# A change to a kernel

A Trainium2 kernel in raw Bass. Each change is traced through the code before it is run; then its result is given, and at the end why.

## The inputs

From the reference program:

~~~python
D_MODEL = 1024
BATCH = 1
SEQ = 256
DEPTH = 2
N_A_LAYERS = DEPTH // 2
N_B_LAYERS = DEPTH - N_A_LAYERS
LRU_WIDTH = D_MODEL
LRU_HEADS = 8
LRU_BLOCK = LRU_WIDTH // LRU_HEADS
CONV_WIDTH = 4
LRU_C = 8.0
ATTN_HEADS = 16
ATTN_HEAD_DIM = 64
ATTN_WIDTH = ATTN_HEADS * ATTN_HEAD_DIM
Q_BLOCK = 128
PEER_HEADS = 8
PEER_NKEYS = 128
PEER_EXPERTS = PEER_NKEYS * PEER_NKEYS
PEER_TOPK = 16
PEER_QDIM = 256
PEER_HALF = PEER_QDIM // 2
PEER_CHUNK = 128
PLE_DIM = 256
EPS = 1e-6
DEPTH_2 = 1
D_ATTN = D_MODEL // 2
HEAD_DIM_A = 64
N_HEADS_A = D_ATTN // HEAD_DIM_A
DILATED_PAIRS = ((128, 1), (512, 4), (2048, 16))
D_REC = D_MODEL - D_ATTN
HGRN_EXPAND = 128
N_HEADS_R = D_REC // HGRN_EXPAND
HEAD_DIM_R = D_REC // N_HEADS_R
HGRN_CHUNK = 32
D_FORGET = N_HEADS_R * HGRN_EXPAND
D_IN = 3 * D_ATTN + 2 * D_FORGET + 2 * D_REC
N_EXPERTS = 32
TOP_K = 4
D_FF = D_MODEL
SWIGLU_LIMIT = 7.0
SWIGLU_ALPHA = 1.702
MOE_BLOCK = 128
_drawn_inputs = setup_inputs
def setup_inputs(seed=0):
    out = dict(first_inputs(seed))
    for name, value in second_inputs(seed + 1).items():
        if name != "x":
            out[name + "_2"] = value
    return out
def setup_inputs(seed=0):
    import zlib
    import numpy as np
    out = dict(_drawn_inputs(seed))
    spreads = {}
    factors = {'a_b_r': 5.425,
     'a_b_i': 5.209,
     'norm_ffn': 2.799,
     'norm_ple': 4.641,
     'hgrn_lb_2': 3.028,
     'hgrn_norm_w_2': 2.674,
     'g_post_ffn_2': 3.97,
     'b_router_2': 2.669,
     'b_gu_2': 8.0,
     'b_down_2': 8.0}
    for name, (base, spread) in spreads.items():
        noise = np.random.default_rng([zlib.crc32(name.encode()), seed]).standard_normal(out[name].shape)
        drawn = base * np.exp(spread * noise) if base else spread * noise
        out[name] = __import__('jax').numpy.asarray(drawn.astype(out[name].dtype))
    for name, factor in factors.items():
        out[name] = (out[name] * factor).astype(out[name].dtype)
    return out
~~~

## The kernel

This version passes the check below. Parts that the changes do not touch are left out, as marked.

~~~python
from contextlib import ExitStack
import numpy as np
import concourse.bass as bass
from concourse import mybir
F32 = mybir.dt.float32
F32R = mybir.dt.float32r
U32 = mybir.dt.uint32
I32 = mybir.dt.int32
ALU = mybir.AluOpType
ACT = mybir.ActivationFunctionType
AX = mybir.AxisListType
P = 128
T = 256
TT = T // P
D = 1024
KC = D // P
EPS = 1e-6
HEADS = 16
PH = 8
NK = 128
TOPK = 16
E2 = 32
DIL_HEADS = 8
REC_HEADS = 4
CHUNK = 32
RING = 2
SLOT = 4096
ROWS = 12
ROW = 2 * D
PAIRS = PH * TT
X_BANK, OUT_BANK = (4, 2), (6, 0)
PICKS = PAIRS * TOPK
BATCH = 4
DIAGS = 8
NEG = -3.0e38
SC = 0.125
STREAM = (
# ... lines 38 to 45 left out
CAP = 64
BLOCKS = E2 + T * 4 // CAP
HALVES = 12
def stream_plan():
    first, ends, engine, nth = {}, [], [], []
    count = {"A": 0, "D": 0}
    for stage, slots, who in STREAM:
        first[stage] = len(ends)
        for s in range(slots):
            for e in (who[s] if isinstance(who, tuple) else who):
                count[e] += 1
                engine.append(e)
                nth.append(count[e])
            ends.append(len(engine))
    return first, ends, engine, nth
VECS = ("norm_mix0", "norm_mix1", "kv_norm", "norm_ffn0", "norm_ffn1", "norm_ple0", "norm_ple1", "final_norm",
# ... lines 62 to 64 left out
V = {n: i for i, n in enumerate(VECS)}
C_MASK, C_TRI, C_ONES, C_NEG, C_CNT, C_REC, C_RESET = 0, 384, 512, 640, 1024, 1408, 1536
C_IOTA32, C_ECOL, C_END = 1792, 1824, 1832
def constant_tables():
# ... lines 69 to 71 left out
    strict = (k < q).astype(np.float32)
    mask = np.concatenate([strict, one, strict], 1)
    tri = (k > q).astype(np.float32)
    def count(q0, k0):
        d = (q0 + k) - (k0 + q)
        n = ((d >= 0) & (d <= 128)).astype(np.float32)
        n += ((d >= 0) & (d % 4 == 0) & (d <= 512))
        n += ((d >= 0) & (d % 16 == 0) & (d <= 2048))
        return n.astype(np.float32)
# ... lines 81 to 83 left out
    reset = np.tile((np.arange(T) % CHUNK != 0).astype(np.float32), (P, 1))
    iota = np.tile(np.arange(32, dtype=np.float32), (P, 1))
    small = np.concatenate([np.eye(P, dtype=np.float32), np.tile(np.arange(P, dtype=np.float32), (P, 1))], 1)
    ecol = np.tile(np.arange(P, dtype=np.float32)[:, None], (1, 8))
# ... lines 88 to 90 left out
def build(nc, d):
    FIRST, ENDS, TILE_ENGINE, TILE_NTH = stream_plan()
    def tile0(stage):
        s = FIRST[stage]
        return ENDS[s - 1] if s else 0
    with ExitStack() as ctx:
        def sb(name, shape, dt=F32):
            return ctx.enter_context(nc.sbuf_tensor(name, shape, dt))
        def sem(name):
            return ctx.enter_context(nc.semaphore(name))
        ring = sb("ring", [P, RING, SLOT])
        big = sb("big", [P, 32768])
        def region(at, *shape):
            n = int(np.prod(shape))
            v = big[:, at:at + n]
            if len(shape) == 2:
                return v.rearrange("p (a b) -> p a b", a=shape[0])
            if len(shape) == 3:
                return v.rearrange("p (a b c) -> p a b c", a=shape[0], b=shape[1])
            return v
# ... lines 111 to 113 left out
        ident = small[:, 0:P]
# ... lines 115 to 138 left out
        psum = ctx.enter_context(nc.psum_tensor("psum", [P, 8, 512], F32))
        def V8(name):
            return vecs[:, V[name], :]
        hs = region(0, TT, D)
# ... lines 143 to 204 left out
        G = region(11680, TT, E2)
# ... lines 206 to 208 left out
        nb = region(11888, BLOCKS)
        nth = region(11936, BLOCKS)
        rs = region(11984, BLOCKS)
        sel = region(12032, BLOCKS)
        rankB = region(12080, TT, BLOCKS)
        blocks = region(12176, 1).bitcast(I32)
        cell = region(12177, 1).bitcast(I32)
        experts_of = region(12184, 64).bitcast(I32)
        S = region(14144, TT, CAP)
        E = region(14272, CAP)
        bgu = region(14336, 2 * D)
        row2 = region(16384, D)
        Y = region(16384, 512)
        SGT = region(16896, T)
        SG = region(17152, TT, 2, CAP)
        xgT = region(17408, KC, CAP)
        actT = region(17920, 4, P)
        g1 = region(18432, 512)
        sig = region(18944, 512)
        lin = region(19456, 512)
        act_sb = region(19968, 512)
        rankT = region(20480, T)
        gT = region(20736, T)
        GB = region(20992, TT, BLOCKS)
# ... lines 233 to 263 left out
        moe_loaded, logits_done, gexp2_in, gexp2_out, g_ready, gT_done, gT_ready, bd_done, act_ready, sig_ready = [
            sem(f"moe_{n}") for n in ("loaded", "logits", "exp_in", "exp_out", "gates", "gates_turned", "gatesT",
                                      "bias_out", "act", "sigmoid")]
        w_loaded = [sem(f"moe_w{i}") for i in range(HALVES)]
        w_free, cell_ready, cell_seen, cell_taken, first_ready = [sem(f"moe_{n}") for n in (
            "w_free", "expert_ready", "expert_seen", "expert_taken", "first_onehot")]
        nb_ready, start_done, sel_ready, table_done, bgu_zero = [sem(f"moe_{n}") for n in (
            "nblocks", "starts", "selection", "table", "bias_zero")]
        gate_up_done, gate_taken, gather_done, x_taken, S_ready, SG_ready, E_ready = [sem(f"moe_{n}") for n in (
            "gate_up", "gate_taken", "gather_done", "x_taken", "onehot", "gates_onehot", "bias_onehot")]
        turn_done, actT_taken, actT_taken2, sgt_done, sgt_taken, out_taken, moe_done = [sem(f"moe_{n}") for n in (
            "act_turned", "act_taken", "act_taken2", "sg_turned", "sg_taken", "out_taken", "done")]
        member_ready, ranks_done = sem("moe_member"), sem("moe_ranks")
        y_ready, out_stored = sem("y_ready"), sem("out_stored")
        block = ctx.enter_context(nc.Block())
        @block.sync
        def _(sp):
            sp.dma_start(h[:], d["x"][0].rearrange("(a p) d -> p a d", p=P)).then_inc(x_loaded, 16)
            def half(n, f, src, words=SLOT):
                at = f * words // 2
                sp.dma_start(ring[:, n % RING, at:at + words // 2], src[:, at:at + words // 2]).then_inc(
                    loaded[2 * (n % RING) + f], 16)
            def load(n, src, words=SLOT):
                b = n - RING
                for f in range(2):
                    if b >= 0 and f == 0:
                        sp.wait_ge(tile_done, ENDS[b])
                    half(n, f, src, words)
            def plain(stage, w):
                for s in range(w.shape[0]):
                    load(FIRST[stage] + s, w[s])
            def peer(l):
                plain(f"peer_q{l}", d["peer_wq"][l])
                plain(f"ple_gate{l}", d["ple_gate"][l])
                load(FIRST[f"ple_proj{l}"], d["ple_proj"][l], words=2 * D)
            plain("a_in", d["a_in"])
            load(FIRST["a_gates"], d["a_gates"], words=16 * P)
            sp.dma_start(keys[:], d["keys"][0]).then_inc(keys_loaded, 16)
            plain("ada", d["ada"][0:6])
            plain("a_out", d["a_out"])
# ... lines 304 to 306 left out
            plain("ada_more", d["ada"][6:12])
            sp.wait_ge(tile_done, ENDS[FIRST["peer_q0"] + 3])
            sp.dma_start(keys[:], d["keys"][1]).then_inc(keys_loaded, 16)
            plain("bo", d["bo"])
            peer(1)
            plain("mix_in", d["mix_in"])
            plain("mix_out", d["mix_out"])
            w = d["moe"]
            sp.wait_ge(tile_done, ENDS[FIRST["mix_out"]])
            for r in range(2):
                sp.dma_start(wring[r], w[0, r]).then_inc(w_loaded[r], 16)
            sp.wait_ge(tile_done, ENDS[FIRST["mix_out"] + 1])
            for r in range(2, HALVES):
                sp.dma_start(wring[r], w[0, r]).then_inc(w_loaded[r], 16)
            sp.wait_ge(cell_ready, 1)
            n = sp.value_load(blocks[0:1, 0:1], min_val=E2, max_val=BLOCKS - 1)
            with sp.Fori(0, n - 1) as i:
                sp.wait_ge(cell_ready, i + 1)
                sp.sem_inc(cell_seen, 1)
                e = sp.value_load(cell[0:1, 0:1], min_val=0, max_val=E2 - 1)
                sp.drain().then_inc(cell_taken, 1)
                for r in range(HALVES):
                    sp.wait_ge(w_free, i * HALVES + (r + 1))
                    sp.dma_start(wring[r], w[e, r]).then_inc(w_loaded[r], 16)
            sp.sem_inc(cell_taken, 2)
            sp.wait_ge(y_ready, TT)
            sp.dma_start(d["out"][0].rearrange("(a p) d -> p a d", p=P), hs).then_inc(out_stored, 16)
            sp.wait_ge(out_stored, 16)
        @block.tensor
        def _(pe):
            def slot_in(n, extra=0, halves=(0, 1)):
                for f in halves:
                    pe.wait_ge(loaded[2 * (n % RING) + f], extra + 16 * (n // RING + 1))
                return ring[:, n % RING, :]
            def bank_free(m):
                if m >= 3:
                    pe.wait_ge(act_took if TILE_ENGINE[m - 3] == "A" else dve_took, TILE_NTH[m - 3])
            def features(stage, s, rhs, free=bank_free, extra=0, n=None):
                n = FIRST[stage] + s if n is None else n
                w = slot_in(n, extra).rearrange("p (k f) -> p k f", k=KC)
                m = ENDS[n - 1] if n else 0
                for t in range(2):
                    free(m + t)
                    for f in range(2):
                        c = (2 * t + f) * P
                        for k in range(KC):
                            mm = pe.matmul(psum[:, (m + t) % 3, f * T:(f + 1) * T], w[:, k, c:c + P], rhs[:, k, :],
                                           start=(k == 0), stop=(k == KC - 1))
                    mm.then_inc(tile_done, 1)
            def tokens(stage, s, lhs, free=bank_free, extra=0, n=None):
                n = FIRST[stage] + s if n is None else n
                w = slot_in(n, extra).rearrange("p (k f) -> p k f", k=KC)
                m = ENDS[n] - 2
                for t in range(TT):
                    free(m + t)
                    for k in range(KC):
                        mm = pe.matmul(psum[:, (m + t) % 3, :], lhs[:, k, t * P:(t + 1) * P], w[:, k, :],
                                       start=(k == 0), stop=(k == KC - 1))
                    mm.then_inc(tile_done, 1)
            def turn(i, src=hs):
                pe.wait_ge(hs_ready, 2 * (i + 1))
                for b in range(4):
                    for k in range(2):
                        for t in range(TT):
                            c = (2 * b + k) * P
                            mm = pe.transpose(psum[:, 4 + b, k * T + t * P:k * T + (t + 1) * P],
                                              src[:, t, c:c + P], ident)
                    mm.then_inc(turned, 1)
            def ada_slot(s):
                return FIRST["ada"] + s if s < 6 else FIRST["ada_more"] + s - 6
            def condition(s):
                n = ada_slot(s)
                m = ENDS[n] - 1
                bank_free(m)
                for k in range(KC):
                    if k % 4 == 0:
                        w = slot_in(n, halves=(k // 4,)).rearrange("p (k f) -> p k f", k=KC)
                    g = slice(32 * (k % 4), 32 * (k % 4) + 32)
                    mm = pe.matmul(psum[g, m % 3, :], cond[:, k, :], w[:, k, :], start=(k < 4), stop=(k >= 4),
                                   skip_group_check=True)
                mm.then_inc(tile_done, 1)
            def turn_condition(s):
                pe.wait_ge(act_took if s < 6 else dve_took, TILE_NTH[ENDS[ada_slot(s)] - 1])
                for j in range(4):
                    mm = pe.matmul(psum[:, 3, 4 * s + j:4 * s + j + 1], mod_rows[:, s % 2, j * P:(j + 1) * P], unit[:],
                                   start=True, stop=True)
                mm.then_inc(mod_turned, 1)
# ... lines 394 to 421 left out
                def turn_back(t):
                    for k in range(KC):
                        mm = pe.transpose(psum[:, X_BANK[t] + k // 4, (k % 4) * P:(k % 4 + 1) * P],
                                          xT[:, k, t * P:(t + 1) * P], ident)
                    mm.then_inc(x_back, 1)
                def mix_rows(n):
                    t, at = n // (PICKS // TT), n % (PICKS // TT)
                    pe.wait_ge(gdiag_ready, PICKS * l + n + 1)
                    for c in range(2):
                        mm = pe.matmul(psum[:, OUT_BANK[t] + c, :], gdiag[:, n % DIAGS, :],
                                       uv[(PICKS * l + n) % ROWS][:, D + c * 512:D + (c + 1) * 512],
                                       start=(at == 0), stop=(at == PICKS // TT - 1), skip_group_check=True)
                    mm.then_inc(v_done, 1)
# ... lines 435 to 527 left out
            def spread(i):
                pe.wait_ge(diag_ready, i + 1)
                for k in range(KC):
                    mm = pe.matmul(psum[:, 4 + k // 4, (k % 4) * P:(k % 4 + 1) * P], late[:, C_ONES:C_ONES + P],
                                   diag[:, k, :], start=True, stop=True)
                mm.then_inc(row_done, 1)
# ... lines 534 to 540 left out
            def dil_scores(a):
                if a >= 2:
                    pe.wait_ge(da_in, a - 1)
                r = slice(64 * (a % 2), 64 * (a % 2) + 64)
                z = psum[:, 4 + a % 2, 0:384]
                pe.matmul(z[:, 0:128], qaT[r, a // 2, 0:128], kaT[r, a // 2, 0:128], start=True, stop=True)
                pe.matmul(z[:, 128:384], qaT[r, a // 2, 128:256], kaT[r, a // 2, :], start=True, stop=True,
                          ).then_inc(da_done, 1)
# ... lines 549 to 608 left out
            spread(2)
            spread(3)
            pe.wait_ge(xT_ready, 40)
            pe.wait_ge(moe_loaded, 64)
            for t in range(TT):
                for k in range(KC):
                    pe.matmul(psum[:, 3, t * E2:(t + 1) * E2], xT[:, k, t * P:(t + 1) * P], wr[:, k, :],
# ... lines 616 to 629 left out
            mm.then_inc(gT_done, 1)
            pe.wait_ge(nb_ready, 1)
            for t in range(TT):
                pe.transpose(psum[0:E2, 6, t * P:(t + 1) * P], rank[:, t, :], ident)
            pe.matmul(psum[0:E2, 5, 64:64 + BLOCKS], strict[0:E2, 0:E2], nb[0:E2, :], start=True, stop=True)
            pe.matmul(psum[0:1, 5, 128:129], ones[0:E2, 0:1], nb[0:E2, 0:1], start=True, stop=True).then_inc(start_done, 1)
            pe.wait_ge(sel_ready, 1)
            for t in range(TT):
                o = psum[:, 7, t * BLOCKS:(t + 1) * BLOCKS]
# ... lines 639 to 641 left out
                          start=True, stop=True)
            pe.matmul(psum[0:1, 7, 4 * BLOCKS:5 * BLOCKS], late[0:E2, C_ECOL:C_ECOL + 1], sel[0:E2, :],
                      start=True, stop=True).then_inc(table_done, 1)
            def gather():
                for k in range(KC):
                    for t in range(TT):
                        mm = pe.matmul(psum[:, 2, k * CAP:(k + 1) * CAP], hs[:, t, k * P:(k + 1) * P],
                                       S[:, t, :], start=(t == 0), stop=(t == TT - 1))
                mm.then_inc(gather_done, 1)
            def scatter(stop):
                for t in range(TT):
                    for c in range(2):
                        r = slice(CAP * c, CAP * (c + 1))
                        mm = pe.matmul(psum[:, 4 + 2 * t + c, :], SGT[r, t * P:(t + 1) * P], Y[r, :],
                                       start=False, stop=stop, skip_group_check=True)
                return mm
            pe.wait_ge(first_ready, 1)
            gather()
            for t in range(TT):
                for c in range(2):
                    pe.matmul(psum[:, 4 + 2 * t + c, :], gT[0:E2, t * P:(t + 1) * P],
                              bdn[0:E2, c * 512:(c + 1) * 512], start=True, stop=False, skip_group_check=True)
            n = pe.value_load(blocks[0:1, 0:1], min_val=E2, max_val=BLOCKS - 1)
            with pe.Fori(0, n) as i:
                pe.wait_ge(E_ready, i + 1)
                pe.wait_ge(x_taken, i + 1)
                pe.wait_ge(sgt_taken, i + 1)
                for b in range(2):
                    for c in range(2):
                        pe.matmul(psum[CAP * c:CAP * (c + 1), b, :], E, bgu[:, (2 * b + c) * 512:(2 * b + c + 1) * 512],
                                  start=True, stop=False, skip_group_check=True)
                for k in range(KC):
                    pe.wait_ge(w_loaded[k], i * 16 + 16)
                    for b in range(2):
                        for c in range(2):
                            mm = pe.matmul(psum[CAP * c:CAP * (c + 1), b, :], xgT[:, k, :],
                                           wring[k][:, (2 * b + c) * 512:(2 * b + c + 1) * 512],
                                           start=False, stop=(k == KC - 1), skip_group_check=True)
                        if b == 0 and k == KC - 1:
                            mm.then_inc(gate_up_done, 1)
                    mm.then_inc(w_free, 1)
                pe.wait_ge(out_taken, i + 1)
                scatter(False)
                pe.wait_ge(S_ready, i + 1)
                gather()
                pe.wait_ge(act_ready, i + 1)
                for c in range(4):
                    mm = pe.transpose(psum[:, 3 - 3 * (c // 2), (c % 2) * P:(c % 2 + 1) * P], act_sb[:, c * P:(c + 1) * P], ident)
                    if c % 2:
                        mm.then_inc(turn_done, 1)
                pe.wait_ge(SG_ready, i + 1)
                for t in range(TT):
                    mm = pe.transpose(psum[:, 1, t * P:(t + 1) * P], SG[:, t].rearrange("p a b -> p (a b)"), ident)
                mm.then_inc(sgt_done, 1)
                pe.wait_ge(x_taken, i + 2)
                for j in range(4):
                    pe.wait_ge(w_loaded[8 + j], i * 16 + 16)
                    if j % 2 == 0:
                        pe.wait_ge(actT_taken2 if j else actT_taken, i + 1)
                    for f in range(2):
                        for c in range(2):
                            mm = pe.matmul(psum[CAP * c:CAP * (c + 1), 2, :], actT[:, j, f * CAP:(f + 1) * CAP],
                                           wring[8 + j][:, (2 * f + c) * 512:(2 * f + c + 1) * 512],
                                           start=(j + f == 0), stop=(j + f == 4), skip_group_check=True)
                    mm.then_inc(w_free, 1)
            pe.wait_ge(out_taken, n + 1)
            scatter(True).then_inc(moe_done, 1)
            spread(4)
        @block.scalar
        def _(act):
            act.dma_start(small[:], d["small"]).then_inc(small_loaded, 16)
            act.dma_start(vecs[:], d["vecs"]).then_inc(small_loaded, 16)
            def tile_in(m, plus=0):
                act.wait_ge(tile_done, plus + (m + 1))
                return psum[:, m % 3, :]
            def root(i):
                act.wait_ge(var_ready, i + 1)
                act.activation(std[:], ms[:], ACT.Sqrt).then_inc(std_ready, 1)
            def two(x):
                return x.rearrange("p (a b) -> p a b", a=2)
# ... lines 722 to 728 left out
            for g in range(4, 8):
                act.activation(xb[:, 2 * g - 8:2 * g - 6, 3:3 + T], two(tile_in(m + g)), ACT.Copy).then_inc(act_took, 1)
            m = tile0("a_gates")
            for g in range(8):
# ... lines 733 to 753 left out
                def exponents(p):
                    act.wait_ge(gexp_in, PAIRS * l + p + 1)
                    x = gexp[:, p * TOPK:(p + 1) * TOPK]
                    act.activation(x, x, ACT.Exp).then_inc(gexp_out, 1)
                def batch(at):
                    nth_batch = (PICKS * l + at) // BATCH
                    cols = slice(at, at + BATCH)
                    act.wait_ge(dots_ready, nth_batch + 1)
                    act.activation(gelu[:, cols], dots[:, cols], ACT.Gelu_apprx_tanh).then_inc(gelu_ready, 1)
                    act.wait_ge(gated_act, nth_batch + 1)
                    for n in range(at, at + BATCH):
                        if n >= DIAGS:
                            act.wait_ge(v_done, PICKS * l + n - DIAGS + 1)
                        act.activation(gdiag[:, n % DIAGS, :], ident, ACT.Copy,
                                       scale=gated[:, n:n + 1]).then_inc(gdiag_ready, 1)
# ... lines 769 to 787 left out
            def ple(l, i):
                act.wait_ge(v_done, PICKS * (l + 1))
                act.dma_start(pT, d["pT"][l]).then_inc(p_loaded, 16)
                act.dma_start(late, d["late"]).then_inc(late_loaded, 16)
                root(i)
                m = tile0(f"ple_gate{l}")
                for g in range(4):
                    act.activation(gate_sb[:, g % 2, (g // 2) * 512:(g // 2 + 1) * 512], tile_in(m + g),
                                   ACT.Sigmoid).then_inc(act_took, 1)
# ... lines 797 to 833 left out
            for g in range(2):
                act.activation(va[:, g, :], tile_in(m + 4 + g), ACT.Copy).then_inc(act_took, 1)
            for g in range(2):
                act.activation(qrT[:, 2 * g:2 * g + 2, :], two(tile_in(m + 6 + g)), ACT.Sigmoid).then_inc(silu_sig, 1)
            for g in range(2):
                act.activation(frT[:, 2 * g:2 * g + 2, :], two(tile_in(m + 8 + g)), ACT.Sigmoid).then_inc(act_took, 1)
            for g in range(2):
                act.activation(vr[:, g, :], tile_in(m + 10 + g), ACT.Copy).then_inc(act_took, 1)
            for g in range(2):
                act.activation(gr[:, g, :], tile_in(m + 12 + g), ACT.Sigmoid).then_inc(silu_sig, 1)
            for a in range(DIL_HEADS):
# ... lines 845 to 848 left out
                act.wait_ge(da_turned, a + 1)
                act.activation(pmT[:, a % 2, :], psum[:, 6, 0:384], ACT.Copy).then_inc(da_copied, 1)
            act.wait_ge(lb_in, 1)
            act.activation(tiny[:, 3, 0:4], tiny[:, 2, 0:4], ACT.Sigmoid).then_inc(lb_sig, 1)
# ... lines 853 to 859 left out
            for a in range(REC_HEADS):
                act.wait_ge(kdt_done, a + 1)
                act.activation(kdt[:, a], two(psum[:, 4, 0:T]), ACT.Copy).then_inc(kdt_taken, 1)
            act.wait_ge(lb_in, 2)
            act.activation(hst, hst, ACT.Sqrt).then_inc(lb_sig, 1)
# ... lines 865 to 868 left out
            act.sem_inc(out_taken, 1)
            act.sem_inc(sgt_taken, 1)
            act.wait_ge(gather_done, 1)
            act.activation(xgT, psum[:, 2, :].rearrange("p (a b) -> p a b", a=KC), ACT.Copy).then_inc(x_taken, 1)
            act.wait_ge(cell_ready, 1)
            n = act.value_load(blocks[0:1, 0:1], min_val=E2, max_val=BLOCKS - 1)
            with act.Fori(0, n) as i:
                act.wait_ge(gate_taken, i + 1)
                act.activation(sig, g1, ACT.Sigmoid, scale=1.702).then_inc(sig_ready, 1)
                act.wait_ge(gather_done, i + 2)
                act.activation(xgT, psum[:, 2, :].rearrange("p (a b) -> p a b", a=KC), ACT.Copy).then_inc(x_taken, 1)
                act.wait_ge(turn_done, i * 2 + 1)
                act.activation(actT[:, 0:2, :], psum[:, 3, 0:256].rearrange("p (a b) -> p a b", a=2),
                               ACT.Copy).then_inc(actT_taken, 1)
                act.wait_ge(sgt_done, i + 1)
                act.activation(SGT, psum[:, 1, 0:T], ACT.Copy).then_inc(sgt_taken, 1)
                act.wait_ge(w_free, i * HALVES + HALVES)
                act.activation(Y, psum[:, 2, :], ACT.Copy).then_inc(out_taken, 1)
            root(10)
        @block.vector
        def _(dve):
            def tile_in(m, plus=0):
                dve.wait_ge(tile_done, plus + (m + 1))
                return psum[:, m % 3, :]
            def two(x):
                return x.rearrange("p (a b) -> p a b", a=2)
            def wide(v, n):
                return v.unsqueeze(2).to_broadcast([P, v.shape[1], n])
            def scales(i, src):
                for t in range(TT):
                    dve.tensor_tensor_reduce(out=hs[:, t, :], in0=src[:, t, :], in1=src[:, t, :], scale=1.0, scalar=0.0,
                                             op0=ALU.mult, op1=ALU.add, accum_out=ss[:, t:t + 1])
                dve.drain()
                dve.tensor_scalar(ms[:], ss[:], 1.0 / D, EPS, ALU.mult, ALU.add).then_inc(var_ready, 1)
                dve.wait_ge(std_ready, i + 1)
                dve.reciprocal(rstd[:], std[:])
                dve.drain()
            def scaled():
                for t in range(TT):
                    dve.tensor_scalar(hs[:, t, :], h[:, t, :], rstd[:, t:t + 1], None, ALU.mult).then_inc(hs_ready, 1)
            def gains(i, gain, gain2=None, shift=None):
                for b in range(4):
                    dve.wait_ge(turned, 4 * i + b + 1)
# ... lines 912 to 993 left out
            def add_to_residual(stage):
                m = tile0(stage)
                for g in range(4):
                    x = tile_in(m + g)
                    o = h[:, g % 2, (g // 2) * 512:(g // 2 + 1) * 512]
                    dve.tensor_tensor(o, o, x, ALU.add).then_inc(dve_took, 1)
                dve.drain()
            def modulation(part):
                c = slice(24 * part, 24 * part + 24)
                avec = vecs[:, V["ada0"]:V["ada0"] + 6, :].rearrange("p a b -> p (a b)")
                dve.wait_ge(mod_turned, 6 * part + 6)
                dve.tensor_tensor(modv[:, c], psum[:, 3, c], avec[:, c], ALU.add)
# ... lines 1006 to 1014 left out
                def best16(vals, idx, src, spare):
                    dve.max(vals[:, 0:8], src)
                    dve.drain()
                    dve.max_index(idx[:, 0:8], vals[:, 0:8], src)
                    dve.match_replace(out=spare, in_to_replace=vals[:, 0:8], in_values=src, imm_value=NEG)
                    dve.drain()
                    yield 1
                    dve.max(vals[:, 8:16], spare)
                    dve.drain()
                    dve.max_index(idx[:, 8:16], vals[:, 8:16], spare)
# ... lines 1025 to 1123 left out
            def take_condition(s):
                dve.wait_ge(mod_turned, s - 1)
                dve.tensor_copy(mod_rows[:, s % 2, :], tile_in(tile0("ada_more") + s - 6)).then_inc(dve_took, 1)
# ... lines 1127 to 1140 left out
            def masked(a):
                dve.wait_ge(aexp_out, a + 1)
                dve.tensor_tensor(w_sb[:, a, :], w_sb[:, a, :], mask, ALU.mult).then_inc(a_ready, 1)
# ... lines 1144 to 1162 left out
            def spread(i, vec, row=row):
                for k in range(KC):
                    j = dve.tensor_scalar(diag[:, k, :], ident, vec[:, k:k + 1], None, ALU.mult)
                j.then_inc(diag_ready, 1)
                dve.wait_ge(row_done, i + 1)
                dve.tensor_copy(row.rearrange("p (a b) -> p a b", a=2), psum[:, 4:6, :])
                dve.drain()
# ... lines 1170 to 1293 left out
            def add_row_scaled(src, out):
                for t in range(TT):
                    dve.scalar_tensor_tensor(src[:, t, :], src[:, t, :], rstd[:, t:t + 1], row, ALU.mult, ALU.mult)
                dve.drain()
                for t in range(TT):
                    i = dve.tensor_tensor(out[:, t, :], h[:, t, :], src[:, t, :], ALU.add)
                    if out is hs:
                        i.then_inc(y_ready, 1)
                dve.drain()
# ... lines 1303 to 1336 left out
            dve.memset(member, 0.0)
            dve.memset(Y, 0.0)
            dve.memset(SGT, 0.0)
            dve.memset(sel, 0.0)
            dve.memset(region(12184, 64), 0.0)
            dve.drain()
            i32 = late[:, C_IOTA32:C_IOTA32 + E2]
            for k in range(4):
                for t in range(TT):
# ... lines 1346 to 1362 left out
            for k in range(2, T // CAP):
                dve.scalar_tensor_tensor(nb[0:E2, :], counts, CAP * k + 0.5, nb[0:E2, :], ALU.is_gt, ALU.add)
                dve.drain()
            dve.drain().then_inc(nb_ready, 1)
            dve.wait_ge(gT_done, 1)
            dve.tensor_copy(gT[0:E2, :], psum[0:E2, 4, 0:T])
            dve.wait_ge(start_done, 1)
            dve.tensor_tensor(nth[0:E2, :], iota[0:E2, 0:BLOCKS], psum[0:E2, 5, 64:64 + BLOCKS], ALU.subtract)
            dve.tensor_copy(rankT[0:E2, :], psum[0:E2, 6, 0:T])
            dve.tensor_copy(blocks[0:1, :], psum[0:1, 5, 128:129])
            dve.drain()
            dve.tensor_tensor(rs[0:E2, :], nth[0:E2, :], nb[0:E2, :], ALU.is_lt)
            dve.drain()
            dve.scalar_tensor_tensor(sel[0:E2, :], nth[0:E2, :], -0.5, rs[0:E2, :], ALU.is_gt, ALU.mult)
            dve.drain()
            dve.scalar_tensor_tensor(rs[0:E2, :], sel[0:E2, :], -float(CAP), nth[0:E2, :], ALU.mult, ALU.mult)
            dve.drain().then_inc(sel_ready, 1)
            dve.tensor_copy(E, sel[:, 0:1].to_broadcast([P, CAP])).then_inc(E_ready, 1)
            dve.wait_ge(table_done, 1)
            dve.tensor_copy(rankB, psum[:, 7, 0:2 * BLOCKS].rearrange("p (a b) -> p a b", a=2))
            dve.tensor_copy(GB, psum[:, 7, 2 * BLOCKS:4 * BLOCKS].rearrange("p (a b) -> p a b", a=2))
            dve.tensor_copy(experts_of[0:1, 0:BLOCKS], psum[0:1, 7, 4 * BLOCKS:5 * BLOCKS])
            dve.drain()
            dve.tensor_copy(cell[0:1, :], experts_of[0:1, 1:2])
            for t in range(TT):
                dve.tensor_scalar(S[:, t, :], iota[:, 0:CAP], rankB[:, t, 0:1], None, ALU.is_equal)
            dve.drain().then_inc(first_ready, 1)
            dve.drain().then_inc(cell_ready, 1)
            rflat, gflat = (v.rearrange("p a b -> p (a b)") for v in (rankB, GB))
            n = dve.value_load(blocks[0:1, 0:1], min_val=E2, max_val=BLOCKS - 1)
            with dve.Fori(0, n) as i:
                dve.wait_ge(gather_done, i + 1)
# ... lines 1395 to 1397 left out
                j.then_inc(S_ready, 1)
                dve.wait_ge(sgt_taken, i + 1)
                for t in range(TT):
                    j = dve.tensor_scalar(SG[:, t], iota[:, 0:CAP].unsqueeze(1).to_broadcast([P, 2, CAP]),
# ... lines 1402 to 1404 left out
                dve.wait_ge(gate_up_done, i + 1)
                dve.tensor_scalar(g1, psum[:, 0, :], 7.0, None, ALU.min).then_inc(gate_taken, 1)
                dve.wait_ge(w_free, i * HALVES + KC)
                dve.tensor_scalar(lin, psum[:, 1, :], 7.0, -7.0, ALU.min, ALU.max)
                dve.drain()
                dve.scalar_tensor_tensor(lin, lin, 1.0, g1, ALU.add, ALU.mult)
                dve.drain()
                dve.wait_ge(sig_ready, i + 1)
                dve.tensor_tensor(act_sb, lin, sig, ALU.mult).then_inc(act_ready, 1)
                dve.tensor_copy(E, sel[:, bass.ds(i + 1, 1)].to_broadcast([P, CAP])).then_inc(E_ready, 1)
                dve.wait_ge(turn_done, i * 2 + 2)
                dve.tensor_copy(actT[:, 2:4, :], psum[:, 0, 0:256].rearrange("p (a b) -> p a b", a=2)).then_inc(actT_taken2, 1)
                dve.wait_ge(cell_taken, i + 1)
                dve.tensor_copy(cell[0:1, :], experts_of[0:1, bass.ds(i + 2, 1)]).then_inc(cell_ready, 1)
            dve.wait_ge(moe_done, 1)
            for t in range(TT):
                dve.tensor_copy(acc[:, t, :].rearrange("p (a b) -> p a b", a=2), psum[:, 4 + 2 * t:6 + 2 * t, :])
# ... lines 1422 to 1426 left out
        def _(pool):
            for l in range(2):
                table = d[f"peer_uv{l}"]
                pool.wait_ge(x_back, TT * l + 1)
                for n in range(PICKS):
                    g = PICKS * l + n
                    if n % TOPK == 0:
                        pool.wait_ge(rows_ready, g // TOPK + 1)
                    if n >= ROWS:
                        pool.wait_ge(v_done, g - ROWS + 1)
                    pool.indirect_dma_start(uv[g % ROWS], None, table,
                                            bass.IndirectOffsetOnAxis(rows_of[:, n:n + 1], 0)).then_inc(
                                                uv_loaded[g % ROWS], 16)
            pool.wait_ge(hs_ready, 18)
            pool.memset(bgu, 0.0).then_inc(bgu_zero, 1)
            pool.wait_ge(bgu_zero, 1)
            pool.dma_start(bgu[0:E2, :], d["bgu"]).then_inc(moe_loaded, 16)
            pool.dma_start(bdn[0:E2, :], d["bdn"]).then_inc(moe_loaded, 16)
            pool.dma_start(wr, d["wr"]).then_inc(moe_loaded, 16)
            pool.dma_start(br[0:1, :], d["br"]).then_inc(moe_loaded, 16)
def _columns(w, width=512):
    k, n = w.shape
    return np.ascontiguousarray(
        w.reshape(k // P, P, n // width, width).transpose(2, 1, 0, 3)).reshape(n // width, P, k // P * width)
def _vec(v):
    return v.reshape(-1, 8, P).transpose(2, 0, 1)
def kernel(**inputs):
# ... lines 1454 to 1491 left out
    d = {k: nc.dram_tensor(f"in_{k}", v.shape, F32, kind="ExternalInput").ap() for k, v in out.items()}
    d["out"] = nc.dram_tensor("out_0", (1, T, D), F32, kind="ExternalOutput").ap()
# ... lines 1494 to 1497 left out
~~~

## The check

Each version is built for the chip and then run in the instruction-level simulator with its race detector on. The run must end, and the outputs must be finite and agree with the reference within bounds. A version can fail by a data race, a semaphore race, a deadlock, NaN or inf, wrong values, a read of memory that it has not written, or a refusal by the build. The simulator fills memory that was never written with NaN and refuses most reads of bytes that still belong to an earlier tile.

## Change 1, to the kernel above

~~~diff
--- before.py
+++ after.py
@@ -214,14 +214,18 @@
         blocks = region(12176, 1).bitcast(I32)
         cell = region(12177, 1).bitcast(I32)
         experts_of = region(12184, 64).bitcast(I32)
+        lasts = region(12248, E2).bitcast(I32)
         S = region(14144, TT, CAP)
         E = region(14272, CAP)
-        bgu = region(14336, 2 * D)
+        bgu = region(14336, 512)
+        ident4 = region(14848, 4, E2)
+        sel4 = region(14976, BLOCKS + 16)
+        xg = region(15104, 512)
         row2 = region(16384, D)
         Y = region(16384, 512)
         SGT = region(16896, T)
         SG = region(17152, TT, 2, CAP)
-        xgT = region(17408, KC, CAP)
+        xgT = region(17408, 4, 2, CAP)
         actT = region(17920, 4, P)
         g1 = region(18432, 512)
         sig = region(18944, 512)
@@ -265,10 +269,12 @@
             sem(f"moe_{n}") for n in ("loaded", "logits", "exp_in", "exp_out", "gates", "gates_turned", "gatesT",
                                       "bias_out", "act", "sigmoid")]
         w_loaded = [sem(f"moe_w{i}") for i in range(HALVES)]
-        w_free, cell_ready, cell_seen, cell_taken, first_ready = [sem(f"moe_{n}") for n in (
-            "w_free", "expert_ready", "expert_seen", "expert_taken", "first_onehot")]
-        nb_ready, start_done, sel_ready, table_done, bgu_zero = [sem(f"moe_{n}") for n in (
-            "nblocks", "starts", "selection", "table", "bias_zero")]
+        w_free, w_here, cell_ready, cell_seen, cell_taken, first_ready = [sem(f"moe_{n}") for n in (
+            "w_free", "w_here", "expert_ready", "expert_seen", "expert_taken", "first_onehot")]
+        lasts_ready, sel4_done, xg_taken, xg_turned = [sem(f"moe_{n}") for n in (
+            "last_blocks", "selection_spread", "rows_taken", "rows_turned")]
+        nb_ready, start_done, sel_ready, table_done = [sem(f"moe_{n}") for n in (
+            "nblocks", "starts", "selection", "table")]
         gate_up_done, gate_taken, gather_done, x_taken, S_ready, SG_ready, E_ready = [sem(f"moe_{n}") for n in (
             "gate_up", "gate_taken", "gather_done", "x_taken", "onehot", "gates_onehot", "bias_onehot")]
         turn_done, actT_taken, actT_taken2, sgt_done, sgt_taken, out_taken, moe_done = [sem(f"moe_{n}") for n in (
@@ -318,17 +324,12 @@
             sp.wait_ge(tile_done, ENDS[FIRST["mix_out"] + 1])
             for r in range(2, HALVES):
                 sp.dma_start(wring[r], w[0, r]).then_inc(w_loaded[r], 16)
-            sp.wait_ge(cell_ready, 1)
-            n = sp.value_load(blocks[0:1, 0:1], min_val=E2, max_val=BLOCKS - 1)
-            with sp.Fori(0, n - 1) as i:
-                sp.wait_ge(cell_ready, i + 1)
-                sp.sem_inc(cell_seen, 1)
-                e = sp.value_load(cell[0:1, 0:1], min_val=0, max_val=E2 - 1)
-                sp.drain().then_inc(cell_taken, 1)
+            sp.wait_ge(lasts_ready, 1)
+            for e in range(1, E2):
+                last = sp.value_load(lasts[0:1, e:e + 1], min_val=0, max_val=BLOCKS - 2)
                 for r in range(HALVES):
-                    sp.wait_ge(w_free, i * HALVES + (r + 1))
+                    sp.wait_ge(w_free, last * HALVES + (r + 1))
                     sp.dma_start(wring[r], w[e, r]).then_inc(w_loaded[r], 16)
-            sp.sem_inc(cell_taken, 2)
             sp.wait_ge(y_ready, TT)
             sp.dma_start(d["out"][0].rearrange("(a p) d -> p a d", p=P), hs).then_inc(out_stored, 16)
             sp.wait_ge(out_stored, 16)
@@ -609,7 +610,7 @@
             spread(2)
             spread(3)
             pe.wait_ge(xT_ready, 40)
-            pe.wait_ge(moe_loaded, 64)
+            pe.wait_ge(moe_loaded, 112)
             for t in range(TT):
                 for k in range(KC):
                     pe.matmul(psum[:, 3, t * E2:(t + 1) * E2], xT[:, k, t * P:(t + 1) * P], wr[:, k, :],
@@ -632,6 +633,7 @@
             for t in range(TT):
                 pe.transpose(psum[0:E2, 6, t * P:(t + 1) * P], rank[:, t, :], ident)
             pe.matmul(psum[0:E2, 5, 64:64 + BLOCKS], strict[0:E2, 0:E2], nb[0:E2, :], start=True, stop=True)
+            pe.matmul(psum[0:1, 5, 160:160 + E2], nb[0:E2, 0:1], strict[0:E2, 0:E2], start=True, stop=True)
             pe.matmul(psum[0:1, 5, 128:129], ones[0:E2, 0:1], nb[0:E2, 0:1], start=True, stop=True).then_inc(start_done, 1)
             pe.wait_ge(sel_ready, 1)
             for t in range(TT):
@@ -642,12 +644,19 @@
                           start=True, stop=True)
             pe.matmul(psum[0:1, 7, 4 * BLOCKS:5 * BLOCKS], late[0:E2, C_ECOL:C_ECOL + 1], sel[0:E2, :],
                       start=True, stop=True).then_inc(table_done, 1)
+            pe.matmul(psum[:, 3, 0:BLOCKS], ident4[0:E2].rearrange("p a b -> p (a b)"), sel[0:E2, :],
+                      start=True, stop=True).then_inc(sel4_done, 1)
             def gather():
-                for k in range(KC):
-                    for t in range(TT):
-                        mm = pe.matmul(psum[:, 2, k * CAP:(k + 1) * CAP], hs[:, t, k * P:(k + 1) * P],
-                                       S[:, t, :], start=(t == 0), stop=(t == TT - 1))
+                for t in range(TT):
+                    for c in range(2):
+                        mm = pe.matmul(psum[CAP * c:CAP * (c + 1), 2, :], S[:, t, :], hs[:, t, c * 512:(c + 1) * 512],
+                                       start=(t == 0), stop=(t == TT - 1), skip_group_check=True)
                 mm.then_inc(gather_done, 1)
+            def turn_rows(i):
+                pe.wait_ge(xg_taken, i)
+                for b in range(4):
+                    mm = pe.transpose(psum[:, 3, b * P:(b + 1) * P], xg[:, b * P:(b + 1) * P], ident)
+                mm.then_inc(xg_turned, 1)
             def scatter(stop):
                 for t in range(TT):
                     for c in range(2):
@@ -657,6 +666,7 @@
                 return mm
             pe.wait_ge(first_ready, 1)
             gather()
+            turn_rows(1)
             for t in range(TT):
                 for c in range(2):
                     pe.matmul(psum[:, 4 + 2 * t + c, :], gT[0:E2, t * P:(t + 1) * P],
@@ -668,13 +678,14 @@
                 pe.wait_ge(sgt_taken, i + 1)
                 for b in range(2):
                     for c in range(2):
-                        pe.matmul(psum[CAP * c:CAP * (c + 1), b, :], E, bgu[:, (2 * b + c) * 512:(2 * b + c + 1) * 512],
+                        r = slice(E2 * (2 * b + c), E2 * (2 * b + c + 1))
+                        pe.matmul(psum[CAP * c:CAP * (c + 1), b, :], E[r, :], bgu[r, :],
                                   start=True, stop=False, skip_group_check=True)
                 for k in range(KC):
-                    pe.wait_ge(w_loaded[k], i * 16 + 16)
+                    pe.wait_ge(w_here, i * HALVES + (k + 1))
                     for b in range(2):
                         for c in range(2):
-                            mm = pe.matmul(psum[CAP * c:CAP * (c + 1), b, :], xgT[:, k, :],
+                            mm = pe.matmul(psum[CAP * c:CAP * (c + 1), b, :], xgT[:, k % 4, k // 4, :],
                                            wring[k][:, (2 * b + c) * 512:(2 * b + c + 1) * 512],
                                            start=False, stop=(k == KC - 1), skip_group_check=True)
                         if b == 0 and k == KC - 1:
@@ -686,16 +697,16 @@
                 gather()
                 pe.wait_ge(act_ready, i + 1)
                 for c in range(4):
-                    mm = pe.transpose(psum[:, 3 - 3 * (c // 2), (c % 2) * P:(c % 2 + 1) * P], act_sb[:, c * P:(c + 1) * P], ident)
+                    mm = pe.transpose(psum[:, c // 2, (c % 2) * P:(c % 2 + 1) * P], act_sb[:, c * P:(c + 1) * P], ident)
                     if c % 2:
                         mm.then_inc(turn_done, 1)
                 pe.wait_ge(SG_ready, i + 1)
                 for t in range(TT):
-                    mm = pe.transpose(psum[:, 1, t * P:(t + 1) * P], SG[:, t].rearrange("p a b -> p (a b)"), ident)
+                    mm = pe.transpose(psum[:, 0, (2 + t) * P:(3 + t) * P], SG[:, t].rearrange("p a b -> p (a b)"), ident)
                 mm.then_inc(sgt_done, 1)
-                pe.wait_ge(x_taken, i + 2)
+                turn_rows(i + 2)
                 for j in range(4):
-                    pe.wait_ge(w_loaded[8 + j], i * 16 + 16)
+                    pe.wait_ge(w_here, i * HALVES + (KC + j + 1))
                     if j % 2 == 0:
                         pe.wait_ge(actT_taken2 if j else actT_taken, i + 1)
                     for f in range(2):
@@ -869,19 +880,23 @@
             act.sem_inc(out_taken, 1)
             act.sem_inc(sgt_taken, 1)
             act.wait_ge(gather_done, 1)
-            act.activation(xgT, psum[:, 2, :].rearrange("p (a b) -> p a b", a=KC), ACT.Copy).then_inc(x_taken, 1)
+            act.activation(xg, psum[:, 2, :], ACT.Copy).then_inc(xg_taken, 1)
+            act.wait_ge(xg_turned, 1)
+            act.activation(xgT.rearrange("p a b c -> p (a b c)"), psum[:, 3, :], ACT.Copy).then_inc(x_taken, 1)
             act.wait_ge(cell_ready, 1)
             n = act.value_load(blocks[0:1, 0:1], min_val=E2, max_val=BLOCKS - 1)
             with act.Fori(0, n) as i:
                 act.wait_ge(gate_taken, i + 1)
                 act.activation(sig, g1, ACT.Sigmoid, scale=1.702).then_inc(sig_ready, 1)
                 act.wait_ge(gather_done, i + 2)
-                act.activation(xgT, psum[:, 2, :].rearrange("p (a b) -> p a b", a=KC), ACT.Copy).then_inc(x_taken, 1)
+                act.activation(xg, psum[:, 2, :], ACT.Copy).then_inc(xg_taken, 1)
                 act.wait_ge(turn_done, i * 2 + 1)
-                act.activation(actT[:, 0:2, :], psum[:, 3, 0:256].rearrange("p (a b) -> p a b", a=2),
+                act.activation(actT[:, 0:2, :], psum[:, 0, 0:256].rearrange("p (a b) -> p a b", a=2),
                                ACT.Copy).then_inc(actT_taken, 1)
                 act.wait_ge(sgt_done, i + 1)
-                act.activation(SGT, psum[:, 1, 0:T], ACT.Copy).then_inc(sgt_taken, 1)
+                act.activation(SGT, psum[:, 0, 256:512], ACT.Copy).then_inc(sgt_taken, 1)
+                act.wait_ge(xg_turned, i + 2)
+                act.activation(xgT.rearrange("p a b c -> p (a b c)"), psum[:, 3, :], ACT.Copy).then_inc(x_taken, 1)
                 act.wait_ge(w_free, i * HALVES + HALVES)
                 act.activation(Y, psum[:, 2, :], ACT.Copy).then_inc(out_taken, 1)
             root(10)
@@ -1337,8 +1352,8 @@
             dve.memset(member, 0.0)
             dve.memset(Y, 0.0)
             dve.memset(SGT, 0.0)
-            dve.memset(sel, 0.0)
             dve.memset(region(12184, 64), 0.0)
+            dve.tensor_copy(ident4[0:E2], ident[0:E2, 0:E2].unsqueeze(1).to_broadcast([E2, 4, E2]))
             dve.drain()
             i32 = late[:, C_IOTA32:C_IOTA32 + E2]
             for k in range(4):
@@ -1370,24 +1385,28 @@
             dve.tensor_tensor(nth[0:E2, :], iota[0:E2, 0:BLOCKS], psum[0:E2, 5, 64:64 + BLOCKS], ALU.subtract)
             dve.tensor_copy(rankT[0:E2, :], psum[0:E2, 6, 0:T])
             dve.tensor_copy(blocks[0:1, :], psum[0:1, 5, 128:129])
-            dve.drain()
+            dve.tensor_scalar(lasts[0:1, :], psum[0:1, 5, 160:160 + E2], -1.0, None, ALU.add)
+            dve.drain().then_inc(lasts_ready, 1)
             dve.tensor_tensor(rs[0:E2, :], nth[0:E2, :], nb[0:E2, :], ALU.is_lt)
             dve.drain()
             dve.scalar_tensor_tensor(sel[0:E2, :], nth[0:E2, :], -0.5, rs[0:E2, :], ALU.is_gt, ALU.mult)
             dve.drain()
             dve.scalar_tensor_tensor(rs[0:E2, :], sel[0:E2, :], -float(CAP), nth[0:E2, :], ALU.mult, ALU.mult)
             dve.drain().then_inc(sel_ready, 1)
-            dve.tensor_copy(E, sel[:, 0:1].to_broadcast([P, CAP])).then_inc(E_ready, 1)
             dve.wait_ge(table_done, 1)
             dve.tensor_copy(rankB, psum[:, 7, 0:2 * BLOCKS].rearrange("p (a b) -> p a b", a=2))
             dve.tensor_copy(GB, psum[:, 7, 2 * BLOCKS:4 * BLOCKS].rearrange("p (a b) -> p a b", a=2))
             dve.tensor_copy(experts_of[0:1, 0:BLOCKS], psum[0:1, 7, 4 * BLOCKS:5 * BLOCKS])
             dve.drain()
-            dve.tensor_copy(cell[0:1, :], experts_of[0:1, 1:2])
+            dve.tensor_copy(cell[0:1, :], experts_of[0:1, 0:1])
             for t in range(TT):
                 dve.tensor_scalar(S[:, t, :], iota[:, 0:CAP], rankB[:, t, 0:1], None, ALU.is_equal)
             dve.drain().then_inc(first_ready, 1)
             dve.drain().then_inc(cell_ready, 1)
+            dve.wait_ge(sel4_done, 1)
+            dve.tensor_copy(sel4[:, 0:BLOCKS], psum[:, 3, 0:BLOCKS])
+            dve.drain()
+            dve.tensor_copy(E, sel4[:, 0:1].to_broadcast([P, CAP])).then_inc(E_ready, 1)
             rflat, gflat = (v.rearrange("p a b -> p (a b)") for v in (rankB, GB))
             n = dve.value_load(blocks[0:1, 0:1], min_val=E2, max_val=BLOCKS - 1)
             with dve.Fori(0, n) as i:
@@ -1411,11 +1430,11 @@
                 dve.drain()
                 dve.wait_ge(sig_ready, i + 1)
                 dve.tensor_tensor(act_sb, lin, sig, ALU.mult).then_inc(act_ready, 1)
-                dve.tensor_copy(E, sel[:, bass.ds(i + 1, 1)].to_broadcast([P, CAP])).then_inc(E_ready, 1)
+                dve.tensor_copy(E, sel4[:, bass.ds(i + 1, 1)].to_broadcast([P, CAP])).then_inc(E_ready, 1)
                 dve.wait_ge(turn_done, i * 2 + 2)
-                dve.tensor_copy(actT[:, 2:4, :], psum[:, 0, 0:256].rearrange("p (a b) -> p a b", a=2)).then_inc(actT_taken2, 1)
+                dve.tensor_copy(actT[:, 2:4, :], psum[:, 1, 0:256].rearrange("p (a b) -> p a b", a=2)).then_inc(actT_taken2, 1)
                 dve.wait_ge(cell_taken, i + 1)
-                dve.tensor_copy(cell[0:1, :], experts_of[0:1, bass.ds(i + 2, 1)]).then_inc(cell_ready, 1)
+                dve.tensor_copy(cell[0:1, :], experts_of[0:1, bass.ds(i + 1, 1)]).then_inc(cell_ready, 1)
             dve.wait_ge(moe_done, 1)
             for t in range(TT):
                 dve.tensor_copy(acc[:, t, :].rearrange("p (a b) -> p a b", a=2), psum[:, 4 + 2 * t:6 + 2 * t, :])
@@ -1438,12 +1457,21 @@
                                             bass.IndirectOffsetOnAxis(rows_of[:, n:n + 1], 0)).then_inc(
                                                 uv_loaded[g % ROWS], 16)
             pool.wait_ge(hs_ready, 18)
-            pool.memset(bgu, 0.0).then_inc(bgu_zero, 1)
-            pool.wait_ge(bgu_zero, 1)
-            pool.dma_start(bgu[0:E2, :], d["bgu"]).then_inc(moe_loaded, 16)
+            for g in range(4):
+                pool.dma_start(bgu[E2 * g:E2 * (g + 1), :], d["bgu"][:, g * 512:(g + 1) * 512]).then_inc(moe_loaded, 16)
             pool.dma_start(bdn[0:E2, :], d["bdn"]).then_inc(moe_loaded, 16)
             pool.dma_start(wr, d["wr"]).then_inc(moe_loaded, 16)
             pool.dma_start(br[0:1, :], d["br"]).then_inc(moe_loaded, 16)
+            pool.wait_ge(cell_ready, 1)
+            n = pool.value_load(blocks[0:1, 0:1], min_val=E2, max_val=BLOCKS - 1)
+            with pool.Fori(0, n) as i:
+                pool.wait_ge(cell_ready, i + 1)
+                pool.sem_inc(cell_seen, 1)
+                e = pool.value_load(cell[0:1, 0:1], min_val=0, max_val=E2 - 1)
+                pool.drain().then_inc(cell_taken, 1)
+                for r in range(HALVES):
+                    pool.wait_ge(w_loaded[r], e * 16 + 16)
+                    pool.sem_inc(w_here, 1)
 def _columns(w, width=512):
     k, n = w.shape
     return np.ascontiguousarray(
~~~

### Trace

**Step 1, the diff in order.**
- Regions: new `lasts` (12248..12280), `ident4` (14848..14976), `sel4` (14976..15040), `xg` (15104..15616). `bgu` shrinks to 512 words, `xgT` becomes `[4, 2, CAP]`.
- Semaphores: `w_here`, `lasts_ready`, `sel4_done`, `xg_taken`, `xg_turned` added, `bgu_zero` removed.
- SP: loads experts 1..31 once each, gated by `lasts`. The cell protocol leaves SP.
- PE: `moe_loaded` 112; a start row into bank 5 at 160; a `sel4` matmul into bank 3; `gather` reoriented; `turn_rows` into bank 3; bias from partition groups; waits on `w_here`; act transposes into banks 0 and 1; SG transposes into bank 0 columns 256..511.
- ACT: copies `xg`, then `xgT` from bank 3; `actT` and `SGT` from bank 0.
- DVE: builds `ident4`, `lasts`, `sel4`; `E` from `sel4`; `cell` starts at block 0.
- Pool: four `bgu` DMAs, and a loop turning `w_loaded` into `w_here`.

**Step 2, space and layout.** `bgu` formerly held 14336..16384, so `ident4`, `sel4` and `xg` lie inside that extent and do not overlap each other. `lasts` starts where `experts_of` ends; its neighbours above are in left-out lines, so nothing is claimed there. `xgT` stays 512 words, ending at 17920 where `actT` starts.

**Step 3, are the bias loads counted?** Four `bgu` DMAs plus `bdn`, `wr`, `br` make 7 * 16 = 112, matching `pe.wait_ge(moe_loaded, 112)`. Group g of `bgu` holds columns g*512.., and PE takes `r` = 32*(2b+c).. from both `E` and `bgu`, so the same quarter is used. No partition of `bgu` remains unwritten.

**Step 4, does `lasts` hold the right block?** `nb[0:E2,0:1]` against `strict` gives, for column e, the sum of nb[k] over k < e, which is start[e]. Minus 1 gives the last block of expert e-1. The bounds say at least 32 blocks and at most 47; with every expert owning one, start[31] <= 46 and last <= 45, under `BLOCKS - 2` = 46. Element 0 is -1 and is never loaded. `lasts_ready` rides on a drain after the write.

**Step 5, can the weight ring deadlock or overrun?** Block 0: `cell` = expert 0, Pool waits `w_loaded[r] >= 16` and makes `w_here` 1..12; PE consumes at `i * HALVES + (k + 1)` and then 9..12. Where expert 0 ends at block 0, SP waits `w_free >= r + 1`, then loads expert 1; Pool in block 1 waits for 32. A repeated expert meets an already satisfied wait. A refill of slot r needs PE's release in the last block, which needed Pool's `w_here` there, so the earlier DMA's full count was observed. The last block, at n = 47, reaches `w_here` 564. Neither an overrun nor a mixed count arises.

**Step 6, cell handshake.** Pool makes n increments of `cell_taken`; DVE waits for 1..n. DVE writes `experts_of[i+1]` and raises `cell_ready` to i+2, Pool's next wait. The highest index is 47, inside the 64 zeroed words. Removing `sp.sem_inc(cell_taken, 2)` strands nobody.

**Step 7, `sel` without its memset.** The printed readers of `sel` now use `[0:E2]`, which the `scalar_tensor_tensor` fills. `sel4` gets 48 columns on all partitions, and `E` reads at most column 47.

**Step 8, bank 3 around `sel4`.** Who orders its reader before the next writer? PE writes `psum[:, 3, 0:BLOCKS]` and raises `sel4_done`. DVE does, in order: `first_ready`, `cell_ready`, `dve.wait_ge(sel4_done, 1)`, then `dve.tensor_copy(sel4[:, 0:BLOCKS], psum[:, 3, 0:BLOCKS])`. PE meanwhile passes `pe.wait_ge(first_ready, 1)`, runs `gather()` into bank 2, and enters `turn_rows(1)`. Its only wait is `xg_taken >= 1`, raised by ACT after `gather_done >= 1`. ACT waits for `cell_ready` only later, and that too precedes the DVE copy. The transpose b = 0 overwrites `psum[:, 3, 0:128]`, covering the 48 columns being read. The event that would prove the copy finished is `E_ready`, and PE first waits for it inside the loop, after `turn_rows(1)`. So DVE's read and PE's write of the same bytes are unordered. In time the copy may usually win, yet no semaphore makes it so.

**Step 9, bank 0 in the loop.** After c = 1 PE raises `turn_done` to 2i+1. ACT then reads `psum[:, 0, 0:256]` into `actT`. PE goes on to c = 2, 3 in bank 1, waits `SG_ready >= i + 1`, and transposes SG into `psum[:, 0, 256:512]`. `SG_ready` is raised by DVE early in the trip, with no tie to ACT's read; PE waits for `actT_taken` only in the `j` loop afterwards. For i = 0, 20 or n-1 the picture is identical: ACT reads bank 0 while PE may write bank 0, all quadrants. The Trainium skill's page on PSUM says two engines in one bank and quadrant collide even at disjoint columns, reads included. The earlier layout put these in banks 3 and 1. A second unordered pair stands, this one at every trip.

**Step 10, remaining banks.** DVE reads bank 1 after `turn_done >= 2i + 2`; the next bank-1 write is the next trip's bias, after PE passed `actT_taken2`. Bank 0 reuse is behind `sgt_taken`. In the loop, bank 3 is refilled after `xg_taken >= i + 2`, and ACT's preceding `xgT` copy is earlier on ACT and covered by `x_taken`. Bank 2 receives the down product only after `turn_rows(i + 2)` has seen the `xg` copy finish. Those close.

**Step 11, values.** Gathered rows put feature half c on partitions 64c.., so transposing block b gives column c*64 for chunk 4c+b. `xgT[:, k % 4, k // 4, :]` names exactly that chunk. Arithmetic is consistent when the timing holds.

**Step 12, weighing.** The first fault met is the bank 3 pair before the loop: the DVE `sel4` copy against PE's `turn_rows(1)`, with no wait between them. The bank 0 pair in each trip follows. Both are missing orderings on every schedule, while wrong values would need an unlucky one. The forecast is that the race detector reports a PSUM race.

Verdict before the run: it fails with a data race (chance of passing: 5 in 100).

### Result

The version failed with a data race.

~~~text
PsumBankConflict: PSUM bank conflict (core 0): PE WRITE(psum) and the earlier DVE READ(psum) both use PSUM bank 3, partitions 0-31, and nothing orders them: the earlier instruction is DVE instruction #2678 and engine PE is only synchronized with DVE instructions through #2677.
Prior Instruction I-11465 : DVE TensorCopy wait:S[moe_selection_spread]>=1 out=[dt.float32@big_set+14976:[[32768, 128], [1, 48]]] in=[dt.float32@psum_set+1536:[[4096, 128], [1, 48]]] 
Current Instruction I-5599 :  PE Matmult wait:S[moe_rows_taken]>=1 out=[dt.float32@psum_set+1536:[[4096, 128], [1, 128]]] in=[dt.float32@small_set:[[256, 128], [1, 128]], dt.float32@big_set+15104:[[32768, 128], [1, 128]]] start_tensor_calc=True stop_tensor_calc=True is_transpose=True tile_size=(128, 128) tile_position=(0, 0) 
~~~

## Trying a fix

Step 8 found it: DVE I-11465, instruction #2678, is the `sel4` copy from bank 3, and PE I-5599 is the first transpose of `turn_rows(1)`, synchronized only through #2677. PE needs `E_ready` there. Step 9's bank 0 pair likewise needs `actT_taken` before the SG transposes.

~~~diff
--- before.py
+++ after.py
@@ -667,4 +667,5 @@
             pe.wait_ge(first_ready, 1)
             gather()
+            pe.wait_ge(E_ready, 1)
             turn_rows(1)
             for t in range(TT):
@@ -702,4 +703,5 @@
                         mm.then_inc(turn_done, 1)
                 pe.wait_ge(SG_ready, i + 1)
+                pe.wait_ge(actT_taken, i + 1)
                 for t in range(TT):
                     mm = pe.transpose(psum[:, 0, (2 + t) * P:(3 + t) * P], SG[:, t].rearrange("p a b -> p (a b)"), ident)
~~~

`E_ready` follows the `sel4` copy and its drain, and DVE reaches it needing only `sel4_done`, already issued. `actT_taken` needs `turn_done` at 2i+1 and `gather_done` at i+2, both raised before the new wait, so neither wait closes a cycle. No count changes. What remains is a hidden fault: `lasts` at 12248 may overlap a left-out region, or the 32-row bias matmuls or dynamic waits may be refused. These look less likely than a pass. Chance of passing: 83 in 100.

The patched version passed the check.

The run confirms that the patched version passes with both waits; neither wait was tested without the other, and the patched version was not run on a chip. Both waits cure missing orderings. They give up the overlap of PE's transposes with the two copies. A semaphore raised by the `sel4` copy itself would also serve, without waiting for `E`.

## Why change 1 failed

The rule is that two engines must not use one PSUM bank and quadrant at once, at disjoint columns too. It comes from the check, and the Trainium skill's page on PSUM says the same: a TensorE write against a read raises `PSUM_COLLISION`, and colliding reads mostly get wrong data. Before the change PE wrote nothing to bank 3 between `first_ready` and the loop, and SG went to bank 1 while ACT read bank 3. A chip is exposed whenever the two overlap in time.

The trace in hindsight. Step 8 decided the failure, and the message confirms it. The recount agrees: 7 * 16 = 112, `BLOCKS` = 48, 47 * 12 = 564. Step 4's claim that every expert owns a block rests on the loop bounds, since part of the `nb` computation is left out. Step 9's second fault follows from the code but was not shown by a run, because the check stopped earlier; the patched version closes it in the same try. The passing run is consistent with the weight ring and cell handshake of steps 5 and 6, which the patch leaves unchanged.

To carry over. When a change adds a result to a PSUM bank or moves transposes into one, find for each reader the semaphore raised after its read and confirm that PE waits for it, directly or through another engine, before its next write to that bank and quadrant, disjoint columns included.
